# A change to a kernel

A Trainium2 kernel in raw Bass. Each change is traced through the code before it is run; then its result is given, and at the end why.

## The inputs

From the reference program:

~~~python
D_MODEL = 1024
BATCH = 1
SEQ = 1024
DEPTH = 2
DEC_BATCH = 8
DEC_SEQ = 16
PAST_LEN = 256
CHUNK = 64
N_EVEN = (DEPTH + 1) // 2
N_ODD = DEPTH // 2
EPS = 1e-6
F32 = jnp.float32
FOX_HEADS = 8
FOX_HEAD_DIM = 64
FOX_WIDTH = FOX_HEADS * FOX_HEAD_DIM
FOX_QBLOCK = 128
FOX_F_BIAS = 4.0
ML_HEADS = 4
ML_HEAD_DIM = 128
ML_WIDTH = ML_HEADS * ML_HEAD_DIM
ML_CONV = 4
ML_F_BIAS = 3.0
GLA_HEADS = 4
GLA_DK = 128
GLA_DV = 256
GLA_KW = GLA_HEADS * GLA_DK
GLA_VW = GLA_HEADS * GLA_DV
GLA_RANK = 16
GLA_TAU = 16.0
D_FF = 4 * D_MODEL
EVEN_SPLITS = (FOX_WIDTH, FOX_WIDTH, FOX_WIDTH, FOX_HEADS,
               2 * ML_WIDTH, ML_WIDTH, ML_WIDTH, ML_HEADS, ML_HEADS)
EVEN_IN = 3 * FOX_WIDTH + FOX_HEADS + 4 * ML_WIDTH + 2 * ML_HEADS
ODD_SPLITS = (GLA_KW, GLA_KW, GLA_VW, GLA_VW, GLA_RANK)
ODD_IN = 2 * GLA_KW + 2 * GLA_VW + GLA_RANK
kernel_name = "fox_mlstm_gla_streaming_step"
_drawn_inputs = setup_inputs
def setup_inputs(seed: int = 0) -> dict:
    key = jax.random.key(seed)
    ks = iter(jax.random.split(key, 32))
    def nrm(shape, scale=1.0):
        return jax.random.normal(next(ks), shape, F32) * scale
    D = D_MODEL
    return {
        "x_prompt": nrm((BATCH, SEQ, D)),
        "x_sample": nrm((DEC_BATCH, DEC_SEQ, D)),
        "cache_fox_k": nrm((N_EVEN, DEC_BATCH, PAST_LEN, FOX_HEADS, FOX_HEAD_DIM)),
        "cache_fox_v": nrm((N_EVEN, DEC_BATCH, PAST_LEN, FOX_HEADS, FOX_HEAD_DIM)),
        "cache_fox_logf": jax.nn.log_sigmoid(FOX_F_BIAS + nrm((N_EVEN, DEC_BATCH, PAST_LEN, FOX_HEADS))),
        "state_mlstm_c": nrm((N_EVEN, DEC_BATCH, ML_HEADS, ML_HEAD_DIM, ML_HEAD_DIM), 0.5),
        "state_mlstm_n": nrm((N_EVEN, DEC_BATCH, ML_HEADS, ML_HEAD_DIM), 0.5),
        "state_mlstm_m": nrm((N_EVEN, DEC_BATCH, ML_HEADS)),
        "state_mlstm_conv": nrm((N_EVEN, DEC_BATCH, ML_CONV - 1, 2 * ML_WIDTH)),
        "state_gla_s": nrm((N_ODD, DEC_BATCH, GLA_HEADS, GLA_DK, GLA_DV)),
        "norm_mix": 1.0 + nrm((DEPTH, D), 0.05),
        "norm_ffn": 1.0 + nrm((DEPTH, D), 0.05),
        "norm_final": 1.0 + nrm((D,), 0.05),
        "w_in_even": nrm((N_EVEN, D, EVEN_IN), D ** -0.5),
        "b_fox_f": FOX_F_BIAS + nrm((N_EVEN, FOX_HEADS), 0.5),
        "conv_w_ml": nrm((N_EVEN, ML_CONV, 2 * ML_WIDTH), ML_CONV ** -0.5),
        "conv_b_ml": nrm((N_EVEN, 2 * ML_WIDTH), 0.02),
        "b_ml_i": nrm((N_EVEN, ML_HEADS), 0.1),
        "b_ml_f": ML_F_BIAS + nrm((N_EVEN, ML_HEADS), 0.5),
        "g_ml": 1.0 + nrm((N_EVEN, ML_WIDTH), 0.05),
        "w_in_odd": nrm((N_ODD, D, ODD_IN), D ** -0.5),
        "w_gla_a2": nrm((N_ODD, GLA_RANK, GLA_KW), GLA_RANK ** -0.5),
        "b_gla_a": nrm((N_ODD, GLA_KW), 0.02),
        "g_gla": 1.0 + nrm((N_ODD, GLA_VW), 0.05),
        "w_out": nrm((DEPTH, D, D), D ** -0.5),
        "w_ff1": nrm((DEPTH, D, D_FF), D ** -0.5),
        "w_ff2": nrm((DEPTH, D_FF, D), D_FF ** -0.5),
    }
def setup_inputs(seed=0):
    import zlib
    import numpy as np
    out = dict(_drawn_inputs(seed))
    spreads = {}
    factors = {'cache_fox_logf': 2.783, 'b_gla_a': 5.824, 'g_gla': 3.23}
    for name, (base, spread) in spreads.items():
        noise = np.random.default_rng([zlib.crc32(name.encode()), seed]).standard_normal(out[name].shape)
        drawn = base * np.exp(spread * noise) if base else spread * noise
        out[name] = __import__('jax').numpy.asarray(drawn.astype(out[name].dtype))
    for name, factor in factors.items():
        out[name] = (out[name] * factor).astype(out[name].dtype)
    return out
~~~

## The kernel

This version passes the check below. Parts that the changes do not touch are left out, as marked.

~~~python
from contextlib import ExitStack
import numpy as np
import concourse.bass as bass
from concourse import mybir
F32 = mybir.dt.float32
F32R = mybir.dt.float32r
ALU = mybir.AluOpType
ACT = mybir.ActivationFunctionType
AX = mybir.AxisListType
P = 128
D = 1024
KC = D // P
SEQ, NSEQ, STEP, PAST = 1024, 8, 16, 256
T = SEQ + NSEQ * STEP
NT = T // P
PT = SEQ // P
GN = T // 3
FH, FD = 8, 64
MH, MD = 4, 128
GH, GK, GV = 4, 128, 256
# ... lines 21 to 25 left out
BIG = 1e30
TAU = 16.0
LEVELS = [64, 32, 16, 8, 4, 2, 1]
UNIT = 4672
# ... lines 30 to 32 left out
C_ID, C_MQ, C_MC, C_MB, C_ONE, C_MW, C_IND, C_C16 = 0, 128, 256, 384, 512, 640, 880, 888
C_N = 904
def constants():
    a, b = np.arange(P)[:, None], np.arange(P)[None, :]
    same = (a // STEP) == (b // STEP)
    c = np.zeros((P, C_N), np.float32)
    c[:, C_ID:C_ID + P] = np.eye(P)
    c[:, C_MQ:C_MQ + P] = np.where(b <= a, 0, -BIG)
# ... lines 41 to 48 stand in the diff
    sel = np.zeros((P, 8, P), np.float32)
    for h in range(8):
        sel[h, h, :] = 1
    gmask = np.zeros((P, 8, P), np.float32)
    for i, w in enumerate(LEVELS):
        gmask[:, i] = (a // (2 * w) == b // (2 * w)) & (a % (2 * w) < w) & (b % (2 * w) >= w)
    gmask[:, 7] = np.eye(P)
    later = np.zeros((P, 3, 384), np.float32)
    strict = (b < a).astype(np.float32)
# ... lines 58 to 64 left out
def link(eng, sem, count, instruction):
    count[0] += 1
    instruction.then_inc(sem, 1)
    eng.wait_ge(sem, count[0])
def streaming_step(nc, i, o, scratch, park_mo, park_mv, park_gv, park_cb):
    ctx = ExitStack()
    with ctx:
        def sb(name, shape):
            return ctx.enter_context(nc.sbuf_tensor(name, shape, F32))
        def sem(name):
            return ctx.enter_context(nc.semaphore(name))
# ... lines 76 to 79 left out
        def span(start, end, of=pairs):
            q = start // (2 * UNIT)
            assert end <= (q + 1) * 2 * UNIT
            return of[q][:, start - q * 2 * UNIT:end - q * 2 * UNIT]
# ... lines 84 to 89 left out
        spare = sb("spare", [P, 2048])
# ... lines 91 to 96 left out
        ps = ctx.enter_context(nc.psum_tensor("ps", [P, 8, 512], F32))
# ... lines 98 to 108 left out
        def mask(c, n=P):
            return masks[:, c:c + n]
        ident = mask(C_ID)
# ... lines 112 to 118 left out
        stat = few(32)
# ... lines 120 to 122 left out
        dve_own, act_own, pool_own = sem("dve_own"), sem("act_own"), sem("pool_own")
# ... lines 124 to 132 left out
        fm_ready, fm_taken, tmj_ready, tmj_taken, gate_ready = (
            sem(n) for n in ("fm_ready", "fm_taken", "tmj_ready", "tmj_taken", "gate_ready"))
        conv_done, zeroed = sem("conv_done"), sem("zeroed")
        Z_CONV, Z_QB, Z_QGB, Z_RESET, Z_QEB = 1, 2, 3, 5, 6
        g_raw, g_a, g_b, g_rows, g_tr, g_cols = (sem(n) for n in ("g_raw", "g_a", "g_b", "g_rows", "g_tr", "g_cols"))
        fkT_ready, fkT_taken = sem("fkT_ready"), sem("fkT_taken")
# ... lines 139 to 146 stand in the diff
        rows_in = [sem("rows_in0"), sem("rows_in1")]
        slot_moved = [sem(f"slot_moved{r}") for r in range(4)]
        m_rows, m_sk, m_dm, m_w, m_g, m_q, m_a, m_kw, m_o, m_num, m_sq, m_u, m_cn = (
            sem("m_" + n) for n in ("rows", "sk", "dm", "w", "g", "q", "a", "kw", "o", "num", "sq", "u", "cn"))
# ... lines 151 to 196 left out
        def lo_of(pool, n, blk=0):
            pool.wait_ge(hi_ready, blk * 4 + (n + 1))
            pool.tensor_tensor(split[:, n % 2, 1, :], raw[:, n % 2, :], split[:, n % 2, 0, :], ALU.subtract).then_inc(lo_ready, 1)
# ... lines 200 to 204 left out
        PASSES = ((0, 0), (0, 1), (1, 0))
# ... lines 206 to 213 left out
        def wide(k):
# ... lines 215 to 224 left out
        MQ, MK, FK, FQ = fm(4), fm(5), fm(6), fm(7)
        FV, MO = tm(0, 512), fm(6)
# ... lines 227 to 251 left out
        def norm_act(act, own, between):
            x, hi, _, _ = norms[0]
            _, junk, _ = norm_parts(0)
# ... lines 255 to 268 left out
        def scaled(dve, k, n):
            x = norms[k][0]
            xs, _, gain_ = norm_parts(k)
# ... lines 272 to 304 left out
        def tile_turn(pe, k, n):
            xs, _, _ = norm_parts(k)
# ... lines 307 to 333 left out
        def norm_pe(pe):
            xs, _, _ = norm_parts(0)
# ... lines 336 to 362 left out
        def group(job):
            g = 3 * (job % 2)
            return ps[:, g:g + 3, 0:GN]
        def as_groups(row):
            return row.rearrange("p (g t) -> p g t", g=3)
# ... lines 368 to 484 left out
        def mlp_act(act, layer, base, hid, own):
            def body(blk, last):
# ... lines 487 to 489 left out
                for j in range(HC):
# ... lines 491 to 496 left out
                    act.activation(as_groups(HTMP_[j % 2]), ps[:, b:b + 3, 0:GN], ACT.Relu).then_inc(ff_relu, 1)
# ... lines 498 to 514 left out
        def mlp_dve(dve, layer, x, hid):
            def body(blk, last):
                for j in range(HC):
                    tmp = HTMP_[j % 2]
                    dve.wait_ge(ff_relu, blk * HC + (layer * FF // P + j + 1))
                    dve.tensor_tensor(tmp, tmp, tmp, ALU.mult).then_inc(ff_sq, 1)
                    dve.wait_ge(ff_hi, blk * HC + (layer * FF // P + j + 1))
                    dve.tensor_tensor(hid[1][:, j], tmp, hid[0][:, j], ALU.subtract).then_inc(ff_lo, 1)
# ... lines 523 to 535 left out
            def final_tiles(add):
                for n in range(NT + 1):
# ... lines 538 to 547 left out
                    dve.scalar_tensor_tensor(out=unit(0, D, (m % 4) * D), in0=x[:, m], scalar=rstd[:, m:m + 1],
                                             in1=norm_parts(4)[2], op0=ALU.mult, op1=ALU.mult).then_inc(y_ready, 1)
            blocks(dve, body)
        base2 = 2 * UNIT
        F_LOG, F_TMP, F_SUM = spare[32:40, 0:T], glrow[32:40, :], sel.rearrange("p h t -> p (h t)")[32:40, :]
        M_LOG, M_TMP = spare[0:4, 0:T], glrow[0:4, :]
        I_PROMPT, I_SAMPLE = sel.rearrange("p h t -> p (h t)")[0:4, :], spare[0:4, 1920:2048]
# ... lines 555 to 558 left out
        enmT = few(NT * MH).rearrange("p (n h) -> p n h", n=NT)
        ibT = few(NT * MH).rearrange("p (n h) -> p n h", n=NT)
# ... lines 561 to 567 stand in the diff
        QP = [[split_row[:, 3 * T + 1024 * (2 * r + q):3 * T + 1024 * (2 * r + q + 1)] for q in range(2)] for r in range(2)]
# ... lines 569 to 579 stand in the diff
            return span(place[0] - n, place[0])
        place[0] = base2 + 4096
        SEQ_IN = [take(2048), lend[:, T:T + 2048], raw[:, 0], raw[:, 1]]
        SP = [take(384) for _ in range(2)]
        SPT = [take(384).rearrange("p (j r) -> p j r", j=3) for _ in range(2)]
        R_OLD, R_NEW, UPTO = take(256), take(128), take(128)
        STRICT, PLF = take(128), take(128).rearrange("p (j r) -> p j r", j=2)
        HEADS = [take(128) for _ in range(2)]
        assert place[0] <= base2 + 2 * UNIT
        SEQ_IN += [span(base2 + 2048 * r, base2 + 2048 * r + 2048) for r in range(2)]
# ... lines 590 to 631 left out
        RING = []
# ... lines 633 to 667 left out
        def _(sp):
            def place_of(n, chunk):
                return raw[:, n % 2, :].rearrange("p (k n) -> p k n", n=chunk)
            def load(n, src):
# ... lines 672 to 678 left out
                else:
                    sp.dma_start(place_of(n, COLS), src).then_inc(raw_in[n % 2], 16)
# ... lines 681 to 690 left out
            def seq_load(b):
                for buf, src in ((KIN, i["cache_fox_k"]), (VIN, i["cache_fox_v"])):
                    sp.dma_start(buf[b], src[0, b].rearrange("(j p) h d -> p j (h d)", p=P)).then_inc(seq_in[b // 2], 16)
            def attention_loads():
# ... lines 695 to 697 left out
                rows = o["p_fox_v"][0, 0].rearrange("(n p) h d -> p n (h d)", p=P)
                sp.dma_start(FV[:, 0:2], rows[:, 0:2]).then_inc(fv_in[0], 16)
                sp.dma_start(FV[:, 2:PT], rows[:, 2:PT]).then_inc(fv_in[1], 16)
                sp.dma_start(FV[:, PT], o["s_fox_v"][0].rearrange("b t h d -> (b t) (h d)")).then_inc(fv_in[1], 16)
                sp.dma_start(STRICT, i["c_later"][:, 0:P]).then_inc(const_in, 16)
                for j in range(2):
# ... lines 704 to 713 stand in the diff
                sp.dma_start(NB[0:NSEQ, :], i["state_mlstm_n"][0].rearrange("b h d -> b (h d)")).then_inc(c_in, 16)
                for h in range(MH):
                    sp.dma_start(CRAW[h], i["state_mlstm_c"][0, :, h].rearrange("b e d -> e b d")).then_inc(c_in, 16)
            for n, src in enumerate(first_slabs):
                if n == OUT0:
                    attention_loads()
                load(n, src)
# ... lines 721 to 730 left out
            def mlp(layer, base):
                w1 = i["w_ff1"][layer].rearrange("(k p) (b n) -> b p k n", p=P, n=COLS)
                w2 = i["w_ff2"][layer].rearrange("(b k p) n -> b p k n", p=P, k=HC)
                with sp.Fori(0, BLOCKS) as blk:
                    for j, w in ((0, w1), (1, w1), (2, w2), (3, w2)):
                        n = base + j
                        sp.wait_ge(lo_ready, blk * 4 + (n - 1))
                        src = w[bass.ds(blk * 2 + j, 1)] if j < 2 else w[bass.ds(blk, 1), :, :, (j - 2) * 512:(j - 1) * 512]
                        src = src.rearrange("o p k n -> (o p) k n")
                        sp.dma_start(place_of(n, COLS if j < 2 else 512), src).then_inc(raw_in[n % 2], 16)
            mlp(0, MLP0)
            for n, src in enumerate(odd_slabs):
                load(ODD + n, src)
                if ODD + n == OUT1 + 1:
# ... lines 745 to 752 left out
                    for g in range(3):
                        at = slice(3 * g * D, (3 * g + 3) * D)
                        sp.dma_start(wide(6)[:, at], scratch[:, at]).then_inc(x_in[g], 16)
            mlp(1, MLP1)
        @block.gpsimd
        def _(pool):
            outs, pown = [0], [0]
            def put(dst, src):
                outs[0] += 16
                pool.dma_start(dst, src).then_inc(out_done, 16)
# ... lines 763 to 786 left out
                    pool.dma_start(piece_to(j), PIECE_ST[j % 3]).then_inc(piece_out[j % 3], 16)
            def all_pieces_out(n):
# ... lines 789 to 795 stand in the diff
            last.then_inc(zeroed, 1)
            for m in range(1, OUT0 - 1):
                lo_of(pool, m + 1)
                if m in (8, 9):
                    for c in (2 * m - 16, 2 * m - 15):
                        pool.wait_ge(fm_taken, 16 + c + 1)
# ... lines 802 to 805 left out
            with nc.allow_non_contiguous_dma(reason="36 values"):
                put(o["p_mlstm_m"][0].rearrange("o h -> h o"), MM[:, SEQ - 1:SEQ])
                put(o["s_mlstm_m"][0].rearrange("b h -> h b"), MM[:, SEQ + STEP - 1:T:STEP])
            sums_row(0)
# ... lines 810 to 845 stand in the diff
            leave(pool, pool_stage)
            enter(pool, S_FOXS)
# ... lines 848 to 859 left out
            def gated_queries(n):
# ... lines 861 to 863 left out
                pool.tensor_tensor(QG[n % 2], MQ[:, :, n * P:(n + 1) * P], GB[n % 2], ALU.mult).then_inc(m_q, 1)
            def heads_scaled(n):
# ... lines 866 to 868 left out
                pool.tensor_tensor(HST[n], NUM[n % 2][:, :, 0:128], HSC[:, n].unsqueeze(2).broadcast_to([P, MH, MD]),
                                   ALU.mult).then_inc(h_hs, 1)
# ... lines 871 to 909 left out
            pool.dma_start(scratch, wide(2)).then_inc(park_moves, 16)
# ... lines 911 to 998 left out
        def _(pe):
            pe.wait_ge(const_in, 16)
            pe.wait_ge(param_in, 16 * 6)
            pe.transpose(ps[:, 0, 0:56], unit(0, P)[0:56, :], ident[0:56, 0:56]).then_inc(par_tr, 1)
# ... lines 1003 to 1011 left out
            def fm_jobs(jobs, base, before):
                for j in range(jobs):
                    if j % 2 == 0:
                        pe.wait_ge(lo_ready, base + j // 2 + 1)
                    if j >= 2:
                        pe.wait_ge(fm_taken, before + j - 1)
# ... lines 1018 to 1024 left out
            def keys_turn(n):
                if n == 0:
                    pe.wait_ge(fm_taken, 20)
# ... lines 1028 to 1043 left out
            pe.wait_ge(fm_taken, 19)
# ... lines 1045 to 1054 left out
            def scores(j):
                h, q = fox_jobs[j]
                width = (q + 1) * P
                pe.wait_ge(f_qz, h + 2)
                if j >= 2:
                    pe.wait_ge(f_p, j - 1)
                for c in range(0, width, 512):
# ... lines 1062 to 1070 stand in the diff
            def probs(j):
                h, q = fox_jobs[j]
# ... lines 1073 to 1107 stand in the diff
                pe.wait_ge(seq_in[b // 2], 64)
                if b >= 1:
                    pe.wait_ge(s_kta, b)
                    pe.wait_ge(s_ktd, b)
                for j in range(2):
                    for c in range(4):
                        at = c * 256 + j * P
                        last = pe.transpose(ps[:, at // 512, at % 512:at % 512 + P], KIN[b][:, j, c * P:(c + 1) * P], ident)
# ... lines 1116 to 1124 left out
            def seq_scores(b):
                pe.wait_ge(s_kta, b + 1)
                pe.wait_ge(s_ktd, b + 1)
                if b == 0:
                    pe.wait_ge(s_rows, 1)
# ... lines 1130 to 1137 left out
                pe.matmul(out[:, 256:384], ident, mask(C_MW + 112 - STEP * b), start=False, stop=True).then_inc(s_s, 1)
# ... lines 1139 to 1155 left out
            def seq_turn(b):
# ... lines 1157 to 1159 left out
                pe.transpose(ps[:, 6, 0:P], HEADS[b % 2], ident).then_inc(s_ot, 1)
# ... lines 1161 to 1314 left out
            def ring_ready(e):
                if e >= 4:
                    what, n, _ = RING[e - 4]
# ... lines 1318 to 1384 left out
            for h in range(GH):
                pe.wait_ge(l_qeb, h + 1)
                pe.wait_ge(rows_in[h % 2], 64 + 32 * (h // 2 + 1))
# ... lines 1388 to 1408 left out
        def _(act):
            own = [0]
            rows = unit(0, P)
            for r, src in ((0, i["conv_w_ml"][0].rearrange("j (c p) -> (j c) p", p=P)),
# ... lines 1413 to 1416 left out
                act.dma_start(rows[r:r + src.shape[0], :], src).then_inc(param_in, 16)
# ... lines 1418 to 1434 left out
            for j in range(20):
# ... lines 1436 to 1439 left out
                if j < KC:
# ... lines 1441 to 1445 left out
                    act.activation(u[:, 3 + 2 * GN:3 + SEQ], ps[:, g + 2, 0:256], ACT.Copy)
                    link(act, act_own, own, act.activation(
                        conv_seq(j)[:, :, 3:], ps[:, g + 2, 256:384].rearrange("p (b t) -> p b t", b=NSEQ), ACT.Copy))
                    act.activation(conv_out(j)[:, 0:SEQ], u[:, 0:SEQ], ACT.Identity, scale=conv_w[:, 0, j:j + 1],
                                   bias=conv_b[:, j:j + 1])
# ... lines 1451 to 1457 stand in the diff
                    if j >= 18:
                        act.wait_ge(row_out[j % 2], 16)
                    act.activation(as_groups(GATE_ST[j % 2]), group(j), ACT.Sigmoid).then_inc(fm_taken, 1)
# ... lines 1461 to 1474 left out
            act.activation(as_groups(F_LOG), ps[32:40, 0:3, 0:GN], ACT.Identity, bias=gbias[32:40, 0:1]).then_inc(g_raw, 1)
            act.activation(I_PROMPT[:, 0:2 * GN].rearrange("p (g t) -> p g t", g=2), ps[0:4, 0:2, 0:GN], ACT.Identity,
                           bias=gbias[0:4, 1:2])
            act.activation(I_PROMPT[:, 2 * GN:SEQ], ps[0:4, 2, 0:256], ACT.Identity, bias=gbias[0:4, 1:2])
            act.activation(I_SAMPLE, ps[0:4, 2, 256:384], ACT.Identity, bias=gbias[0:4, 1:2]).then_inc(g_raw, 1)
            for j in range(4 * NT):
# ... lines 1481 to 1486 left out
                if j == 1:
                    act.wait_ge(g_a, 1)
                    link(act, act_own, own, act.activation(M_TMP, M_TMP, ACT.Exp))
                    act.activation(M_TMP, M_TMP, ACT.Ln, bias=1.0).then_inc(g_b, 1)
                if j == 3:
                    act.wait_ge(g_a, 2)
                    link(act, act_own, own, act.activation(F_TMP, F_TMP, ACT.Exp))
                    act.activation(F_TMP, F_TMP, ACT.Ln, bias=1.0).then_inc(g_b, 1)
                if j % 2 == 0 and 4 <= j <= 20:
                    keys_out(j // 2 - 2)
                if j == 22:
                    act.wait_ge(g_tr, 1)
                    act.activation(lfT.rearrange("p n h -> p (n h)"), ps[:, 1, 0:72], ACT.Copy)
# ... lines 1500 to 1536 stand in the diff
                act.wait_ge(s_kt, b + 1)
                if b >= 2:
                    act.wait_ge(s_s, b - 1)
                act.activation(KT2[:, b % 2, 0:2, 0:256], ps[:, 0, :].rearrange("p (c k) -> p c k", c=2), ACT.Copy).then_inc(s_kta, 1)
            def seq_exp(b):
# ... lines 1542 to 1548 stand in the diff
                if b >= 2:
                    act.wait_ge(s_o, b - 1)
# ... lines 1551 to 1558 stand in the diff
                seq_probs(b)
                if b + 1 < NSEQ:
# ... lines 1561 to 1565 left out
            def ml_weights(n):
# ... lines 1567 to 1569 left out
                act.activation(GB[n % 2].rearrange("p h t -> p (h t)"), ps[:, 1, :], ACT.Exp).then_inc(m_g, 1)
# ... lines 1571 to 1585 left out
            def ml_root(n):
                act.wait_ge(h_mean, n + 1)
                link(act, act_own, own, act.activation(HSC[:, n], SSQ[:, n], ACT.Ln))
                act.activation(HSC[:, n], HSC[:, n], ACT.Exp, scale=-0.5).then_inc(h_root, 1)
# ... lines 1590 to 1640 left out
            act.activation(as_groups(GAT)[0:16], ps[0:16, 0:3, 0:GN], ACT.Copy).then_inc(fm_taken, 1)
            for j in range(1, 5):
# ... lines 1643 to 1645 left out
                act.activation(as_groups(GQ[:, j - 1]), group(j), ACT.Copy, scale=GK ** -0.5).then_inc(fm_taken, 1)
# ... lines 1647 to 1691 left out
            def gla_norm(n):
# ... lines 1693 to 1695 left out
                for h in range(GH):
                    last = act.activation(OO[:, h], half_banks(h), ACT.Square,
                                          scale=GV ** -0.5, accum_out=osum[:, h:h + 1])
# ... lines 1699 to 1701 left out
                for h in range(GH):
                    last = act.activation(OO[:, h], half_banks(h), ACT.Copy,
                                          scale=osum[:, 4 + h:5 + h])
# ... lines 1705 to 1729 left out
        def _(dve):
            own = [0]
            def after(ins):
                link(dve, dve_own, own, ins)
# ... lines 1734 to 1738 left out
            def conv(j):
                dve.wait_ge(fm_taken, j + 1)
# ... lines 1741 to 1750 left out
                dve.tensor_copy(convstate[:, j, 3:27].rearrange("p (b t) -> p b t", b=NSEQ),
                                conv_seq(j)[:, :, STEP:STEP + 3]).then_inc(conv_done, 1)
# ... lines 1753 to 1765 left out
            dve.scalar_tensor_tensor(out=M_TMP, in0=M_LOG, scalar=-1.0, in1=M_LOG, op0=ALU.mult, op1=ALU.min).then_inc(g_a, 1)
            dve.scalar_tensor_tensor(out=F_TMP, in0=F_LOG, scalar=-1.0, in1=F_LOG, op0=ALU.mult, op1=ALU.min).then_inc(g_a, 1)
# ... lines 1768 to 1775 left out
            for b, (t, m0) in enumerate(runs):
                last = dve.tensor_tensor_scan(MM[:, t], M_LOG[:, t], i_run(b), m0, ALU.add, ALU.max)
            after(last)
            dve.tensor_tensor(I_PROMPT, I_PROMPT, B_[:, 0:SEQ], ALU.subtract)
            after(dve.tensor_tensor(I_SAMPLE, I_SAMPLE, B_[:, SEQ:T], ALU.subtract))
            dve.tensor_tensor(BM, B_, MM, ALU.subtract)
            dve.wait_ge(g_b, 2)
            after(dve.scalar_tensor_tensor(out=F_LOG, in0=F_LOG, scalar=0.0, in1=F_TMP, op0=ALU.min, op1=ALU.subtract))
# ... lines 1784 to 1845 stand in the diff
                dve.wait_ge(s_kt, b + 1)
# ... lines 1847 to 1858 stand in the diff
                dve.wait_ge(s_o, b + 1)
                if b >= 2:
                    dve.wait_ge(s_ot, b - 1)
                dve.tensor_scalar(HEADS[b % 2], ps[:, 5, 0:P], stat[:, 6 + b % 2:7 + b % 2], None, ALU.mult).then_inc(s_oev, 1)
            def seq_features(b):
                dve.wait_ge(s_ot, b + 1)
                t = slice(SEQ + b * STEP, SEQ + (b + 1) * STEP)
                for r in range(2):
                    last = dve.tensor_copy(FQ[64 * r:64 * r + 64, :, t],
                                           ps[64 * r:64 * r + 64, 6, 0:P].rearrange("p (c x) -> p c x", x=32)[:, :, 16 * r:16 * r + 16])
                last.then_inc(s_ott, 1)
            dve.tensor_tensor(UPTO.rearrange("p (b t) -> p b t", b=NSEQ), mask(C_C16, 16).unsqueeze(1).broadcast_to([P, NSEQ, STEP]),
                              mask(C_IND, 8).unsqueeze(2).broadcast_to([P, NSEQ, STEP]), ALU.mult).then_inc(s_q, 1)
            seq_keys(0)
            for r in range(2):
                dve.tensor_copy(KT2[:, r, :, 256:384], FK[:, :, SEQ:T])
            dve.tensor_copy(EACH[0:64].rearrange("p (x t) -> p x t", t=STEP), ident[0:64, 0:64].unsqueeze(2).broadcast_to([64, 64, STEP]))
            dve.wait_ge(zeroed, Z_QB)
            for r in range(2):
# ... lines 1878 to 1888 stand in the diff
                    seq_features(b - 1)
                seq_out(b)
# ... lines 1891 to 1893 left out
            def ml_mask(n):
# ... lines 1895 to 1898 left out
                dve.tensor_tensor(WT, ps[:, 0, :].rearrange("p (h t) -> p h t", h=MH),
                                  mask(m).unsqueeze(1).broadcast_to([P, MH, P]), ALU.add).then_inc(m_dm, 1)
            def ml_products(n):
# ... lines 1902 to 1905 left out
                dve.tensor_tensor(AT[n % 2], WT, ps[:, 2, :].rearrange("p (h t) -> p h t", h=MH), ALU.mult).then_inc(m_a, 1)
# ... lines 1907 to 2122 left out
~~~

## The check

Each version is built for the chip and then run in the instruction-level simulator with its race detector on. The run must end, and the outputs must be finite and agree with the reference within bounds. A version can fail by a data race, a semaphore race, a deadlock, NaN or inf, wrong values, a read of memory that it has not written, or a refusal by the build. The simulator fills memory that was never written with NaN and refuses most reads of bytes that still belong to an earlier tile. The race detector takes semaphore waits and drains, with what follows from them, as order. Queue order serves between TensorE's matmuls and transposes, except in the row-tile case below; on another engine it does not order a compute instruction's write after an earlier compute instruction's read, whatever the distance. It also counts as data races, when nothing orders them, two engines on one PSUM bank and 32-partition quadrant, reads included; two matmuls from different row tiles of one tiling mode into one bank and quadrant; and two Pool instructions in which different Q7 cores both read or both write the same 16 partitions, the cores being counted from each operand's start partition. A wait on an engine's compute instruction covers its earlier compute instructions. Most reads of SBUF or PSUM bytes last written under another tensor's name are refused, padding included.

## Change 1, to the kernel above

~~~diff
--- before.py
+++ after.py
@@ -41,8 +41,8 @@
     c[:, C_MC:C_MC + P] = np.where(a <= b, 0, -BIG)
     c[:, C_MB:C_MB + P] = np.where((a <= b) & same, 0, -BIG)
     c[:, C_ONE:C_ONE + P] = 1
-    wide = np.full((P, 240), -BIG, np.float32)
-    wide[:, 112:128] = np.where(np.arange(STEP)[None, :] <= (np.arange(P) % STEP)[:, None], 0, -BIG)
+    wide = np.full((P, 240), BIG, np.float32)
+    wide[:, 112:128] = np.where(np.arange(STEP)[None, :] <= (np.arange(P) % STEP)[:, None], 0, BIG)
     c[:, C_MW:C_MW + 240] = wide
     c[:, C_IND:C_IND + 8] = (a // STEP) == np.arange(NSEQ)[None, :]
     c[:, C_C16:C_C16 + 16] = (a % STEP) <= np.arange(STEP)[None, :]
@@ -139,8 +139,8 @@
         fk_out = sem("fk_out")
         fv_in = [sem("fv_in0"), sem("fv_in1")]
         row_out = [sem("row_out0"), sem("row_out1")]
-        f_qz, f_kh, f_nh, f_s, f_mx, f_p, f_pt, f_pts, f_o, f_oev, f_ot = (
-            sem(n) for n in ("f_qz", "f_kh", "f_nh", "f_s", "f_mx", "f_p", "f_pt", "f_pts", "f_o", "f_oev", "f_ot"))
+        f_qz, f_kh, f_nh, f_s, f_mx, f_p, f_pt, f_pts, f_o, f_oev, f_aev = (
+            sem(n) for n in ("f_qz", "f_kh", "f_nh", "f_s", "f_mx", "f_p", "f_pt", "f_pts", "f_o", "f_oev", "f_aev"))
         s_kt, s_kta, s_ktd, s_q, s_r, s_rows, s_s, s_mx, s_p, s_pt, s_pts, s_o, s_oev, s_ot, s_ott = (
             sem("s_" + n) for n in ("kt", "kta", "ktd", "q", "r", "rows", "s", "mx", "p", "pt", "pts", "o", "oev", "ot", "ott"))
         seq_in = [sem(f"seq_in{r}") for r in range(NSEQ // 2)]
@@ -561,7 +561,6 @@
         ecl = few(2 * 32).rearrange("p (r h b) -> p r h b", r=2, h=GH)
         osum = few(8)
         SSQ, DEN, HSC = (few(NT * MH).rearrange("p (n h) -> p n h", n=NT) for _ in range(3))
-        otok = span(base2, base2 + 4096).rearrange("p (b f) -> p b f", b=PT)
         FNROW = sel.rearrange("p h t -> p (h t)")
         KP = [[span(UNIT + 1024 * (2 * r + q), UNIT + 1024 * (2 * r + q + 1), pairs_r) for q in range(2)] for r in range(2)]
         split_row = split.rearrange("p a b n -> p (a b n)")
@@ -569,11 +568,18 @@
         ident_r, mask_r = junk256_r[:, 0:P], junk256_r[:, P:2 * P]
         def head_rows(h):
             r = 64 * (h % 2)
-            return slice(r, r + 64), slice(64 - r, 65 - r)
+            return slice(r, r + 64), slice(64 - r, 128 - r), slice(64 - r, 65 - r), slice(96 - r, 97 - r)
+        def inverse_of(j):
+            return stat[:, 12 + j % 4:13 + j % 4]
         PR = [span(base2 + 6144 + 1024 * r, base2 + 7168 + 1024 * r) for r in range(2)]
-        PTS = [spare[:, 1024 * r:1024 * (r + 1)] for r in range(2)]
+        PTS = [spare[:, 1024 * r:1024 * (r + 1)] for r in range(2)] + [span(base2 + 1024 * r, base2 + 1024 * (r + 1)) for r in range(2)]
         fox_jobs = [(h, q) for h in range(FH) for q in range(PT)]
         NJ = len(fox_jobs)
+        def act_copies(j):
+            long = [i for i, (_, q) in enumerate(fox_jobs[:j]) if q >= 4]
+            return len(long) + max(0, (long[-1] - 2) // 2)
+        def act_inverses(p):
+            return p + 1 + sum(q >= 4 for _, q in fox_jobs[:2 * p + 4])
         place = [base2]
         def take(n):
             place[0] += n
@@ -704,10 +710,10 @@
                     sp.dma_start(PLF[:, j].rearrange("p (b h) -> p b h", b=NSEQ),
                                  i["cache_fox_logf"][0, :, j * P:(j + 1) * P].rearrange("b p h -> p b h")).then_inc(const_in, 16)
                 sp.wait_ge(lo_ready, OUT0)
-                for b in range(4):
+                for b in (0, 1, 2, 3, 5):
                     seq_load(b)
                 enter(sp, S_FOXS)
-                for b in range(4, NSEQ):
+                for b in (4, 6, 7):
                     seq_load(b)
                 enter(sp, S_ML)
                 sp.dma_start(NROW[0:32, :], i["state_mlstm_n"][0].rearrange("b h d -> (b h) d")).then_inc(c_in, 16)
@@ -789,7 +795,7 @@
                 for r in range(3):
                     pool.wait_ge(piece_out[r], 16 * (n // 3))
             def sums_row(h):
-                pool.dma_start(FNROW[head_rows(h)[1]], F_SUM[h:h + 1, :]).then_inc(rows_in[h % 2], 16)
+                pool.dma_start(FNROW[head_rows(h)[2]], F_SUM[h:h + 1, :]).then_inc(rows_in[h % 2], 16)
             enter(pool, S_PROJ0)
             for r in range(3):
                 last = pool.memset(conv_in(r)[:, 0:3], 0.0)
@@ -810,36 +816,35 @@
             sums_row(1)
             pieces_out(3 * NT)
             leave(pool, pool_stage)
-            def low_part(two, src, h):
-                r = head_rows(h)[0]
-                return pool.tensor_tensor(two[1][r], src[r, h // 2, 0:SEQ], two[0][r], ALU.subtract)
-            def low_sums(h):
-                row = head_rows(h)[1]
+            def query_parts(h):
+                r, o = head_rows(h)[:2]
+                pool.wait_ge(f_kh, 2 * h + 2)
+                link(pool, pool_own, pown, pool.tensor_copy(QP[h % 2][0][r], QP[h % 2][1][r]))
+                return pool.tensor_tensor(QP[h % 2][0][o], FQ[r, h // 2, 0:SEQ], QP[h % 2][1][r], ALU.subtract)
+            def key_parts(h):
+                r, o, row, row2 = head_rows(h)
+                pool.wait_ge(f_kh, 2 * h + 1)
+                link(pool, pool_own, pown, pool.tensor_copy(KP[h % 2][0][o], KP[h % 2][0][r]))
+                link(pool, pool_own, pown, pool.tensor_tensor(KP[h % 2][1][r], FK[r, h // 2, 0:SEQ], KP[h % 2][0][r], ALU.subtract))
                 pool.wait_ge(f_nh, h + 1)
-                pool.wait_ge(f_qz, h + 1)
-                k = KP[h % 2]
-                pool.tensor_tensor(k[1][row], FNROW[row], k[0][row], ALU.subtract).then_inc(f_qz, 1)
-            def clear_other(r, part_):
-                return pool.memset(QP[r][part_][head_rows(1 - r)[0]].bitcast(F32), 0.0)
-            def minus_row(r):
-                return pool.memset(QP[r][0][head_rows(r)[1]].bitcast(F32), -1.0)
+                link(pool, pool_own, pown, pool.tensor_tensor(KP[h % 2][1][row2], FNROW[row], KP[h % 2][1][row], ALU.subtract))
+            def gate_columns(h):
+                _, o, row, row2 = head_rows(h)
+                two = QP[h % 2][1]
+                link(pool, pool_own, pown, pool.memset(two[o].bitcast(F32), 0.0))
+                link(pool, pool_own, pown, pool.memset(two[row].bitcast(F32), 1.0))
+                link(pool, pool_own, pown, pool.memset(two[row2].bitcast(F32), 1.0))
             enter(pool, S_FOX)
-            link(pool, pool_own, pown, clear_other(0, 0))
-            minus_row(0)
-            pool.wait_ge(f_kh, 1)
-            low_part(QP[0], FQ, 0).then_inc(f_qz, 1)
-            clear_other(1, 1)
-            link(pool, pool_own, pown, clear_other(1, 0))
-            minus_row(1)
+            gate_columns(0)
+            query_parts(0).then_inc(f_qz, 1)
+            pool.wait_ge(f_qz, 2)
+            gate_columns(1)
             put(o["p_fox_logf"][0, 0].rearrange("(n p) h -> p n h", p=P), lfT[:, 0:PT])
             put(o["s_fox_logf"][0].rearrange("b t h -> (b t) h"), lfT[:, PT])
-            pool.wait_ge(f_qz, 2)
             sums_row(2)
             for h in range(1, FH):
-                pool.wait_ge(f_kh, h + 1)
-                low_part(KP[h % 2], FK, h)
-                low_part(QP[h % 2], FQ, h)
-                low_sums(h)
+                key_parts(h)
+                query_parts(h).then_inc(f_qz, 1)
                 if h + 2 < FH:
                     pool.wait_ge(f_qz, h + 2)
                     sums_row(h + 2)
@@ -1062,9 +1067,9 @@
                     w = min(512, width - c)
                     out = ps[:, 2 * (j % 2) + c // 512, 0:w]
                     last_part = c + w == width
-                    for a, b in PASSES:
-                        last = pe.matmul(out, QP[h % 2][b][:, q * P:(q + 1) * P], KP[h % 2][a][:, c:c + w], start=(a + b == 0),
-                                         stop=(a == 1 and not last_part))
+                    pe.matmul(out, QP[h % 2][0][:, q * P:(q + 1) * P], KP[h % 2][0][:, c:c + w], start=True, stop=False)
+                    last = pe.matmul(out, QP[h % 2][1][:, q * P:(q + 1) * P], KP[h % 2][1][:, c:c + w], start=False,
+                                     stop=not last_part)
                     if last_part:
                         last = pe.matmul(out[:, w - P:w], ident_r, mask_r, start=False, stop=True)
                 last.then_inc(f_s, 1)
@@ -1073,35 +1078,41 @@
                 pe.wait_ge(f_p, j + 1)
                 if j >= 1:
                     pe.wait_ge(f_pts, j)
+                if q >= 4 and j > 4:
+                    pe.wait_ge(f_aev, act_copies(j))
                 for t in range(q + 1):
                     last = pe.transpose(ps[:, 4 + t // 4, (t % 4) * P:(t % 4 + 1) * P], PR[j % 2][:, t * P:(t + 1) * P], ident)
                 last.then_inc(f_pt, 1)
-            def values(j):
-                h, q = fox_jobs[j]
-                if j == 0:
+            def values(p):
+                if p == 0:
                     pe.wait_ge(fv_in[0], 16)
-                if j == 2:
+                if p == 1:
                     pe.wait_ge(fv_in[1], 32)
-                pe.wait_ge(f_pts, j + 1)
-                if j >= 2:
-                    pe.wait_ge(f_oev, j - 1)
-                for t in range(q + 1):
-                    last = pe.matmul(ps[:, 6 + j % 2, 0:FD], PTS[j % 2][:, t * P:(t + 1) * P], FV[:, t, h * FD:(h + 1) * FD],
-                                     start=(t == 0), stop=(t == q))
+                j, (h, q) = 2 * p, fox_jobs[2 * p]
+                pe.wait_ge(f_pts, j + 2)
+                if q >= 4:
+                    pe.wait_ge(f_aev, act_copies(j + 2))
+                if p >= 2:
+                    pe.wait_ge(f_oev, p - 1)
+                v = FV[:, :, h * FD:(h + 1) * FD]
+                for t in range(q + 2):
+                    for s in range(2):
+                        if t <= q + s:
+                            pe.matmul(ps[64 * s:64 * s + 64, 6 + p % 2, 0:P], v[:, t], PTS[(j + s) % 4][:, t * P:(t + 1) * P],
+                                      start=(t == 0), stop=(t == q + s))
+                for s in range(2):
+                    last = pe.matmul(ps[64 * s:64 * s + 64, 6 + p % 2, P:2 * P], inverse_of(j + s).broadcast_to([P, 64]), ident,
+                                     start=True, stop=True)
                 last.then_inc(f_o, 1)
             scores(0)
+            scores(1)
             for j in range(NJ):
-                if j + 1 < NJ:
-                    scores(j + 1)
+                if j + 2 < NJ:
+                    scores(j + 2)
                 probs(j)
-                if j >= 1:
-                    values(j - 1)
-            values(NJ - 1)
-            pe.wait_ge(f_oev, NJ)
-            for n in range(PT):
-                for c in range(4):
-                    last = pe.transpose(ps[:, n, c * P:(c + 1) * P], otok[:, n, c * P:(c + 1) * P], ident)
-                last.then_inc(f_ot, 1)
+                if j % 2 and j >= 3:
+                    values(j // 2 - 1)
+            values(NJ // 2 - 1)
             leave(pe, pe_stage)
             enter(pe, S_FOXS)
             def seq_keys(b):
@@ -1451,7 +1462,7 @@
                     act.activation(sample(conv_out(j)), conv_seq(j)[:, :, 0:STEP], ACT.Identity,
                                    scale=conv_w[:, 0, j:j + 1], bias=conv_b[:, j:j + 1]).then_inc(fm_taken, 1)
                 elif j < 12:
-                    act.activation(as_groups(FQ[:, j - 8]), group(j), ACT.Copy, scale=FD ** -0.5).then_inc(fm_taken, 1)
+                    act.activation(as_groups(FQ[:, j - 8]), group(j), ACT.Copy, scale=-FD ** -0.5).then_inc(fm_taken, 1)
                 elif j < 16:
                     act.activation(as_groups(FK[:, j - 12]), group(j), ACT.Copy).then_inc(fm_taken, 1)
                 else:
@@ -1500,37 +1511,58 @@
                     act.activation(ibT.rearrange("p n h -> p (n h)"), ps[:, 0, 72:108], ACT.Copy)
                     act.activation(enmT.rearrange("p n h -> p (n h)"), ps[:, 0, 108:144], ACT.Exp, scale=-1.0).then_inc(g_cols, 1)
             act.activation(ident_r, ident, ACT.Copy)
-            act.activation(mask_r, mask(C_MQ), ACT.Copy)
+            act.activation(mask_r, mask(C_MQ), ACT.Copy, scale=-1.0)
             leave(act, act_stage)
             enter(act, S_FOX)
             def high_parts(h):
-                r, row = head_rows(h)
+                r = head_rows(h)[0]
                 if h >= 2:
                     act.wait_ge(f_s, PT * (h - 1))
-                act.activation(KP[h % 2][0][r], FK[r, h // 2, 0:SEQ], ACT.Copy)
-                act.activation(QP[h % 2][0][r], FQ[r, h // 2, 0:SEQ], ACT.Copy).then_inc(f_kh, 1)
+                act.activation(KP[h % 2][0][r], FK[r, h // 2, 0:SEQ], ACT.Copy).then_inc(f_kh, 1)
+                act.activation(QP[h % 2][1][r], FQ[r, h // 2, 0:SEQ], ACT.Copy).then_inc(f_kh, 1)
             def high_sums(h):
-                row = head_rows(h)[1]
+                row = head_rows(h)[2]
                 act.wait_ge(rows_in[h % 2], 16 * (h // 2 + 1))
-                act.activation(KP[h % 2][0][row], FNROW[row], ACT.Copy).then_inc(f_nh, 1)
-            high_parts(0)
-            high_sums(0)
-            high_parts(1)
-            high_sums(1)
-            for j, (h, q) in enumerate(fox_jobs):
-                if q == 2 and 1 <= h < FH - 1:
-                    high_parts(h + 1)
-                    high_sums(h + 1)
+                act.activation(KP[h % 2][1][row], FNROW[row], ACT.Copy).then_inc(f_nh, 1)
+            def exponentials(j):
+                h, q = fox_jobs[j]
                 act.wait_ge(f_mx, j + 1)
                 if j >= 2:
                     act.wait_ge(f_pt, j - 1)
                 w = (q + 1) * P
                 src = ps[:, 2 * (j % 2):2 * (j % 2) + 2, :].rearrange("p b k -> p (b k)")[:, 0:w]
-                act.activation(PR[j % 2][:, 0:w], src, ACT.Exp, bias=stat[:, 4 + j % 4:5 + j % 4],
+                act.activation(PR[j % 2][:, 0:w], src, ACT.Exp, scale=-1.0, bias=stat[:, 4 + j % 4:5 + j % 4],
                                accum_out=stat[:, 8 + j % 4:9 + j % 4]).then_inc(f_p, 1)
-            for n in range(PT):
-                act.wait_ge(f_ot, n + 1)
-                act.activation(FQ[:, :, n * P:(n + 1) * P], ps[:, n, :].rearrange("p (c t) -> p c t", c=4), ACT.Copy)
+            def probs_out(j):
+                h, q = fox_jobs[j]
+                if q < 4:
+                    return
+                w = (q - 3) * P
+                act.wait_ge(f_pt, j + 1)
+                if j >= 4:
+                    act.wait_ge(f_o, j // 2 - 1)
+                act.activation(PTS[j % 4][:, 512:512 + w], ps[:, 5, 0:w], ACT.Copy).then_inc(f_aev, 1)
+            def inverses(p):
+                act.wait_ge(f_o, p + 1)
+                if p >= 2:
+                    act.wait_ge(f_oev, p - 1)
+                act.activation(HEADS[p % 2], ps[:, 6 + p % 2, P:2 * P], ACT.Copy).then_inc(f_aev, 1)
+            high_parts(0)
+            high_sums(0)
+            high_parts(1)
+            high_sums(1)
+            exponentials(0)
+            exponentials(1)
+            for j, (h, q) in enumerate(fox_jobs):
+                if j + 2 < NJ:
+                    exponentials(j + 2)
+                probs_out(j)
+                if j % 2 and j >= 3:
+                    inverses(j // 2 - 1)
+                if q == 0 and 1 <= h < FH - 1:
+                    high_parts(h + 1)
+                    high_sums(h + 1)
+            inverses(NJ // 2 - 1)
             leave(act, act_stage)
             enter(act, S_FOXS)
             def seq_keys(b):
@@ -1542,7 +1574,7 @@
                 act.wait_ge(s_mx, b + 1)
                 if b >= 2:
                     act.wait_ge(s_pt, b - 1)
-                act.activation(SP[b % 2], ps[:, 2 + b % 2, 0:384], ACT.Exp, bias=stat[:, 2 + b % 2:3 + b % 2],
+                act.activation(SP[b % 2], ps[:, 2 + b % 2, 0:384], ACT.Exp, scale=-1.0, bias=stat[:, b % 2:b % 2 + 1],
                                accum_out=stat[:, 4 + b % 2:5 + b % 2]).then_inc(s_p, 1)
             def seq_probs(b):
                 act.wait_ge(s_pt, b + 1)
@@ -1551,8 +1583,8 @@
                 act.activation(SPT[b % 2].rearrange("p j r -> p (j r)"), ps[:, 4, 0:384], ACT.Copy).then_inc(s_pts, 1)
             seq_keys(0)
             act.wait_ge(s_r, 1)
-            act.activation(R_OLD[0:64], ps[0:64, 5, 0:256], ACT.Copy)
-            act.activation(R_NEW[0:FH], ps[0:FH, 6, 0:P], ACT.Copy, scale=-1.0).then_inc(s_rows, 1)
+            act.activation(R_OLD[0:64], ps[0:64, 5, 0:256], ACT.Copy, scale=-1.0)
+            act.activation(R_NEW[0:FH], ps[0:FH, 6, 0:P], ACT.Copy).then_inc(s_rows, 1)
             seq_exp(0)
             seq_keys(1)
             for b in range(NSEQ):
@@ -1784,62 +1816,54 @@
             dve.tensor_tensor_scan(F_SUM, F_LOG[:, 0:SEQ], F_LOG[:, 0:SEQ], 0.0, ALU.add, ALU.min).then_inc(g_rows, 1)
             leave(dve, dve_stage)
             enter(dve, S_FOX)
-            k0, (rows0, row0) = KP[0], head_rows(0)
-            dve.memset(QP[0][1][head_rows(1)[0]].bitcast(F32), 0.0)
+            r, other, row, row2 = head_rows(0)
             dve.wait_ge(f_kh, 1)
-            dve.tensor_tensor(k0[1][rows0], FK[rows0, 0, 0:SEQ], k0[0][rows0], ALU.subtract)
+            dve.tensor_copy(KP[0][0][other], KP[0][0][r])
+            dve.tensor_tensor(KP[0][1][r], FK[r, 0, 0:SEQ], KP[0][0][r], ALU.subtract)
             dve.wait_ge(f_nh, 1)
-            dve.tensor_tensor(k0[1][row0], FNROW[row0], k0[0][row0], ALU.subtract).then_inc(f_qz, 1)
+            dve.tensor_tensor(KP[0][1][row2], FNROW[row], KP[0][1][row], ALU.subtract).then_inc(f_qz, 1)
             after(dve.memset(GL_ALL, 0.0))
             def state_rows():
                 dve.tensor_copy(GL[:, 0:P], BM[:, 0:P])
                 dve.tensor_tensor(GL[:, P:SEQ].rearrange("p (n t) -> p n t", t=P), BM[:, P:SEQ].rearrange("p (n t) -> p n t", t=P),
                                   MM[:, P - 1:SEQ - 1:P].unsqueeze(2).broadcast_to([4, PT - 1, P]), ALU.add)
                 return dve.tensor_tensor(sample(GL), sample(BM), mbefore[0:4, 1:9].unsqueeze(2).broadcast_to([4, NSEQ, STEP]), ALU.add)
-            def row_of(j):
-                return (stat[:, c + j % 4:c + 1 + j % 4] for c in (16, 4, 8, 12))
-            def biggest(j, inverse_too):
-                h, q = fox_jobs[j] if j < NJ else (0, 0)
-                if j < NJ:
-                    dve.wait_ge(f_s, j + 1)
-                    top, negative = list(row_of(j))[:2]
-                    src = ps[:, 2 * (j % 2):2 * (j % 2) + 2, :].rearrange("p b k -> p (b k)")[:, 0:(q + 1) * P]
-                    own[0] += 1
-                    dve.tensor_reduce(top, src, AX.X, ALU.max).then_inc(dve_own, 1)
-                    found = own[0]
-                if inverse_too:
-                    total, inverse_ = list(row_of(j - 2))[2:]
-                    own[0] += 1
-                    dve.reciprocal(inverse_, total).then_inc(dve_own, 1)
-                if j < NJ:
-                    dve.wait_ge(dve_own, found)
-                    dve.tensor_scalar(negative, top, -1.0, None, ALU.mult).then_inc(f_mx, 1)
-                return own[0]
+            def least(j):
+                h, q = fox_jobs[j]
+                dve.wait_ge(f_s, j + 1)
+                src = ps[:, 2 * (j % 2):2 * (j % 2) + 2, :].rearrange("p b k -> p (b k)")[:, 0:(q + 1) * P]
+                dve.tensor_reduce(stat[:, 4 + j % 4:5 + j % 4], src, AX.X, ALU.min).then_inc(f_mx, 1)
             def probs_out(j):
                 h, q = fox_jobs[j]
-                w = (q + 1) * P
+                w = min(q + 1, 4) * P
+                dve.wait_ge(f_p, j + 1)
+                if j >= 4:
+                    dve.wait_ge(f_o, j // 2 - 1)
+                dve.reciprocal(inverse_of(j), stat[:, 8 + j % 4:9 + j % 4])
                 dve.wait_ge(f_pt, j + 1)
-                if j >= 2:
-                    dve.wait_ge(f_o, j - 1)
-                dve.tensor_copy(PTS[j % 2][:, 0:w], ps[:, 4:6, :].rearrange("p b k -> p (b k)")[:, 0:w]).then_inc(f_pts, 1)
-            def output(j, inverted):
-                h, q = fox_jobs[j]
-                dve.wait_ge(f_o, j + 1)
-                dve.wait_ge(dve_own, inverted)
-                dve.tensor_scalar(otok[:, q, h * FD:(h + 1) * FD], ps[:, 6 + j % 2, 0:FD], list(row_of(j))[3], None,
-                                  ALU.mult).then_inc(f_oev, 1)
+                dve.tensor_copy(PTS[j % 4][:, 0:w], ps[:, 4, 0:w]).then_inc(f_pts, 1)
+            def output(p):
+                h, q = fox_jobs[2 * p]
+                dve.wait_ge(f_aev, act_inverses(p))
+                for s in range(2):
+                    rows = slice(64 * s, 64 * s + 64)
+                    last = dve.tensor_tensor(FQ[head_rows(h)[0], h // 2, (q + s) * P:(q + s + 1) * P], ps[rows, 6 + p % 2, 0:P],
+                                             HEADS[p % 2][rows], ALU.mult)
+                last.then_inc(f_oev, 1)
             dve.wait_ge(fk_out, 16 * NT)
             dve.wait_ge(out_done, 16 * 2)
             for r in range(3):
                 dve.wait_ge(piece_out[r], 16 * 4 * NT // 3)
-            biggest(0, False)
+            least(0)
             after(state_rows())
+            least(1)
             for j in range(NJ):
-                inverted = biggest(j + 1, j >= 1)
+                if j + 2 < NJ:
+                    least(j + 2)
                 probs_out(j)
-                if j >= 1:
-                    output(j - 1, inverted)
-            output(NJ - 1, biggest(NJ + 1, True))
+                if j % 2 and j >= 3:
+                    output(j // 2 - 1)
+            output(NJ // 2 - 1)
             leave(dve, dve_stage)
             enter(dve, S_FOXS)
             def seq_keys(b):
@@ -1847,12 +1871,11 @@
                 if b >= 2:
                     dve.wait_ge(s_s, b - 1)
                 dve.tensor_copy(KT2[:, b % 2, 2:4, 0:256], ps[:, 1, :].rearrange("p (c k) -> p c k", c=2)).then_inc(s_ktd, 1)
-            def seq_max(b):
+            def seq_least(b):
                 dve.wait_ge(s_s, b + 1)
                 if b >= 2:
                     dve.wait_ge(s_p, b - 1)
-                after(dve.tensor_reduce(stat[:, b % 2:b % 2 + 1], ps[:, 2 + b % 2, 0:384], AX.X, ALU.max))
-                dve.tensor_scalar(stat[:, 2 + b % 2:3 + b % 2], stat[:, b % 2:b % 2 + 1], -1.0, None, ALU.mult).then_inc(s_mx, 1)
+                dve.tensor_reduce(stat[:, b % 2:b % 2 + 1], ps[:, 2 + b % 2, 0:384], AX.X, ALU.min).then_inc(s_mx, 1)
             def seq_out(b):
                 dve.wait_ge(s_p, b + 1)
                 after(dve.reciprocal(stat[:, 6 + b % 2:7 + b % 2], stat[:, 4 + b % 2:5 + b % 2]))
@@ -1878,11 +1901,11 @@
                 last = dve.tensor_copy(QB[64 * r:64 * r + 64, :, :, 16 * r:16 * r + 16],
                                        FQ[64 * r:64 * r + 64, :, SEQ:T].rearrange("p c (b t) -> p c b t", b=NSEQ))
             last.then_inc(s_q, 1)
-            seq_max(0)
+            seq_least(0)
             seq_keys(1)
             for b in range(NSEQ):
                 if b + 1 < NSEQ:
-                    seq_max(b + 1)
+                    seq_least(b + 1)
                 if b + 2 < NSEQ:
                     seq_keys(b + 2)
                 if b >= 1:
~~~

### Trace

1. Hunks in order.
 - Constants: `C_MW` changes sign.
 - Semaphores: `f_ot` goes and `f_aev` comes.
 - Buffers: `otok` goes. `head_rows` gives four slices, `inverse_of` is stat columns 12..15, and `PTS` gets four slots, two of them in base2..base2+2048. `act_copies` and `act_inverses` are counts.
 - SP: batch 5 loads before `S_FOXS`.
 - Pool: the `QP`/`KP` split layout changes.
 - PE: two score matmuls replace three; values come in pairs, transposed, in banks 6/7.
 - ACT: negated `FQ`, mask and exponentials; bank 5 copies; inverse copies into `HEADS`.
 - DVE: `least`, `probs_out`, `output` into `FQ`, `seq_least`.

2. Do two matmuls still give the score? For h=0, `head_rows` is 0:64, 64:128, 64:65, 96:97.
 - First matmul: `QP[0][0]` holds q_hi in 0:64 and q_lo in 64:128, against `KP[0][0]` with k_hi in both halves. That gives q_hi·k_hi + q_lo·k_hi.
 - Second: `QP[0][1]` holds q_hi in 0:64, zeros above and 1.0 at 64 and 96. `KP[0][1]` holds k_lo in 0:64, sum_hi at 64 and sum_lo at 96. That gives q_hi·k_lo + sum.
 - The three old products and the gate sum are all there. The remaining upper rows of `KP[.][1]` meet zeros. The old pass (1,0) likewise multiplied those rows of `KP[.][1]` by the cleared half of `QP[.][0]`, and it gave finite results, so the bytes are readable and finite.

3. Signs. `scale=-FD ** -0.5` gives -q·k, and `memset(two[row], 1.0)` gives +sum where -1.0 gave -sum. `mask_r` has `scale=-1.0`, so +1e30. The minimum m is minus the old maximum, and `Exp` with `scale=-1.0` and bias m is exp(old - oldmax). In the decode part, `R_OLD` takes -1 and `R_NEW` loses its -1, `C_MW` is +BIG, and `QB` comes from the negated `FQ`. All terms flip together.

4. Split ordering. ACT increments `f_kh` at 2h+1 after K and at 2h+2 after Q. Pool waits on exactly those. `f_qz` gets 1 from DVE and 1 from `query_parts(0)`, and Pool waits for 2 before any further increment; head h needs h+2. For h=2, `high_parts` waits `f_s` 8, the end of head 0 in slot 0. That guards the Pool writes too, since they follow `f_kh`.

5. Pool core hazards. The Trainium skill, on the GPSIMD engine, says successive Pool instructions are no barrier between the Q7 cores. All steps are `link`ed except the last subtraction of `query_parts`; for h=1..5 a wait on `f_qz` follows. From h=6 to h=7 there is none. `query_parts(6)` reads 0:64 and writes 64:128; the first copy of `key_parts(7)` reads 64:128 and writes 0:64 of `KP[1][0]`. Reads share no partitions, writes share none, and the buffers differ. The next link covers the earlier instruction.

6. Does `act_copies` match the ACT order? Per j it runs `exponentials(j+2)`, `probs_out(j)`, then `inverses(j//2-1)` for odd j from 3. Before the copy of job 4, j=3 gave one inverse, so the copy makes `f_aev` 2; `act_copies(5)` = 1 + (4-2)//2 = 2. Job 5: 2 + 1 = 3, which agrees. Job 63: 32 + 30 = 62; inverses at j=3..61 are 30. `act_inverses(0)` = 1 + 0 = 1; p=2 gives 3 + 4 = 7, and jobs 4..7 with inverses 0..2 make 7. p=31 gives 64, the total.

7. Can the loops stall? At trip j PE does `scores(j+2)`, needing `f_p` j+1 from ACT trip j-2. `probs(j)` needs `f_pts` j from DVE trip j-1. `values(p)` at j=2p+3 needs `f_pts` 2p+2, from trip 2p+1. DVE `output(p)` waits for the ACT inverse of trip 2p+3, which waits for PE of that trip. `probs_out(4)` needs `f_o` 1, from PE trip 3. `high_parts(h+1)` needs `f_s` 8h at ACT trip 8h, long met. No cycle appears.

8. Slots. `PTS[j%4]` for j=4 waits `f_o` 1, meaning `values(0)` read jobs 0 and 1; j=6 waits 2. `inverse_of(4)` has the same wait. `stat[8+j%4]` is rewritten by `exponentials(j+4)` after `f_mx` j+5, which follows the reciprocal on DVE. `stat[4+j%4]` is rewritten by `least(j+4)` after `f_s` j+5, hence after `f_p` j+3. `HEADS[p%2]` waits `f_oev` p-1. `HEADS` lies at base2+8448, past `PR`'s end at base2+8192.

9. PSUM. DVE reads bank 4 only and ACT bank 5. `probs` rewrites 4 after `f_pts` and 5 after `act_copies`. In bank 6/7 ACT's inverse read precedes DVE's through `f_aev`, and `values(p)` waits `f_oev` p-1 to reuse it. The two 64-row halves are different column tiles with all 128 contraction rows, so no row-tile clash. The PSUM page says `first_mm` clears bits over the bank by written quadrants, not data; the halves are in different quadrants, and the inverse matmul with `start=True` comes after both groups have stopped. The sums stand.

10. Values and output. `v[:, t]` stationary gives [64 features, 128 queries]; the broadcast reciprocal against `ident` gives the inverse of each query in every row. p=0 uses t=0,1, covered by `fv_in[0]`. `output` writes `FQ[64*(h%2).., h//2]`, feature h*64+d, the layout the removed transposes produced. Head h's queries were read before its `f_qz`, so overwriting is ordered. One PSUM and one SBUF input start at the same partition, which is legal. Decode columns SEQ:T stay.

11. Decode stats. `seq_least(b)` rewrites `stat[b%2]` after `s_p` b-1, so `seq_exp(b-2)` has read its bias. The waits removed with `f_ot` had only the removed transposes as partners.

12. Early load of batch 5. The mapping of `KIN`/`VIN` is left out. `SEQ_IN[5]` is base2+2048..4096 if one entry serves one batch; the freed `otok` upper half, while the new `PTS` slots take the lower half, and batch 4 stays late. What used those bytes before `S_FOX`, and whether `lo_ready` at OUT0 orders it, is not printed. `seq_in[2]` still totals 64 for batches 4 and 5.

13. Weighing: signs, counts, slots and banks close on printed lines. The riskiest new access is ACT's share of `PTS` in bank 5, closed by `pe.wait_ge(f_aev, act_copies(j))`. The early load of batch 5 is the one place resting on unseen lines; a data race there is the likeliest failure. The forecast is a pass.

Verdict before the run: it passes the check (chance of passing: 73 in 100).

### Result

The version passed the check. It also gave the right result on a Trainium2 chip.

## Why change 1 passed

A near version failed with a data race:

~~~text
RaceCondition: Serialization hazard (Pool instruction with Q7 core 0 writing SBUF partitions 96-111 then Pool instruction with Q7 core 2 writing SBUF partitions 96-111): the earlier instruction is Pool instruction #76 and engine Pool is only synchronized with Pool instructions through #74 when the current instruction issues; two Q7 cores both reading, or both writing, the same 16 SBUF partitions at the same time can corrupt data and hang the Pool engine (seen on trn2 hardware). Make the Pool engine wait for the earlier instruction's completion before it issues the current one.
Earlier instruction:
[cut]
~~~

From that version to this one (the hunks that bear on the fault; one other is left out):

~~~diff
--- before.py
+++ after.py
@@ -820,26 +820,26 @@
                 r, o = head_rows(h)[:2]
                 pool.wait_ge(f_kh, 2 * h + 2)
-                pool.tensor_copy(QP[h % 2][0][r], QP[h % 2][1][r])
+                link(pool, pool_own, pown, pool.tensor_copy(QP[h % 2][0][r], QP[h % 2][1][r]))
                 return pool.tensor_tensor(QP[h % 2][0][o], FQ[r, h // 2, 0:SEQ], QP[h % 2][1][r], ALU.subtract)
             def key_parts(h):
                 r, o, row, row2 = head_rows(h)
                 pool.wait_ge(f_kh, 2 * h + 1)
-                pool.tensor_copy(KP[h % 2][0][o], KP[h % 2][0][r])
-                pool.tensor_tensor(KP[h % 2][1][r], FK[r, h // 2, 0:SEQ], KP[h % 2][0][r], ALU.subtract)
+                link(pool, pool_own, pown, pool.tensor_copy(KP[h % 2][0][o], KP[h % 2][0][r]))
+                link(pool, pool_own, pown, pool.tensor_tensor(KP[h % 2][1][r], FK[r, h // 2, 0:SEQ], KP[h % 2][0][r], ALU.subtract))
                 pool.wait_ge(f_nh, h + 1)
-                return pool.tensor_tensor(KP[h % 2][1][row2], FNROW[row], KP[h % 2][1][row], ALU.subtract)
+                link(pool, pool_own, pown, pool.tensor_tensor(KP[h % 2][1][row2], FNROW[row], KP[h % 2][1][row], ALU.subtract))
             def gate_columns(h):
                 _, o, row, row2 = head_rows(h)
                 two = QP[h % 2][1]
                 link(pool, pool_own, pown, pool.memset(two[o].bitcast(F32), 0.0))
-                pool.memset(two[row].bitcast(F32), 1.0)
-                return pool.memset(two[row2].bitcast(F32), 1.0)
+                link(pool, pool_own, pown, pool.memset(two[row].bitcast(F32), 1.0))
+                link(pool, pool_own, pown, pool.memset(two[row2].bitcast(F32), 1.0))
             enter(pool, S_FOX)
             gate_columns(0)
             query_parts(0).then_inc(f_qz, 1)
+            pool.wait_ge(f_qz, 2)
             gate_columns(1)
             put(o["p_fox_logf"][0, 0].rearrange("(n p) h -> p n h", p=P), lfT[:, 0:PT])
             put(o["s_fox_logf"][0].rearrange("b t h -> (b t) h"), lfT[:, PT])
-            pool.wait_ge(f_qz, 2)
             sums_row(2)
             for h in range(1, FH):
~~~

The change could most easily have broken in the Pool code that builds the split operands. Its instructions start at partitions 0, 32, 64 and 96, so the same 16 partitions can fall to different Q7 cores.

`gate_columns(0)` memsets `two[row2]` at start 96, where core 0 has partitions 96-111. `query_parts(0)` then writes `QP[h % 2][0][o]` from start 64, where core 2 has 96-111.

In the near version the `two[row]` and `two[row2]` memsets had no `link`. The wait on `f_kh` is for ACT and orders nothing on Pool. The message names a core 0 write and then a core 2 write of partitions 96-111. Its earlier instruction is #76, and Pool is synchronized only through #74. Likely #74 is the linked memset of `two[o]`, #76 the `two[row2]` memset, and the later one the subtraction.

Here `link(pool, pool_own, pown, pool.memset(two[row2].bitcast(F32), 1.0))` makes Pool wait for completion first. The same wrapping in `key_parts` and `query_parts`, and `pool.wait_ge(f_qz, 2)` moved before `gate_columns(1)`, cover the later neighbours.

The deciding rule is stated in the check and in the message. The Trainium skill's GPSIMD page adds that consecutive Pool instructions are no barrier between cores.

The trace in hindsight. The forecast was right. Step 5 decided it: every Pool step is linked except the last subtraction of `query_parts`. A wait on `f_qz` follows that one for h=0 to 5, and from h=6 to h=7 the two instructions share no partitions on the read side or on the write side. Step 5 did not work out the start 96 against start 64 pair that the near version hit.

The counts recomputed agree: `f_aev` 2 and 3 at jobs 4 and 5, 62 at job 63, 64 in all, and `HEADS` at base2+8448.

Step 12 rested on left-out lines, the `KIN`/`VIN` mapping and the earlier use of those bytes. The pass settles that doubt for the simulator.

To carry over. When a change adds Pool instructions whose operands start at different partitions, count the Q7 cores from each operand's start, and check that a wait that covers the earlier one's completion, or an explicit drain of Pool, separates any two that read, or write, the same 16 partitions through different cores.
